# A change to a kernel

A Trainium2 kernel in raw Bass for eight cores. Each change is traced through the code before it is run; then its result is given, and at the end why.

## The inputs

From the reference program:

~~~python
D_MODEL = 1024
BATCH = 16
SEQ = 2048
DEPTH = 1
D_FF = 2816
N_HEADS = 8
QK_NOPE_DIM = 64
QK_ROPE_DIM = 32
QK_HEAD_DIM = QK_NOPE_DIM + QK_ROPE_DIM
V_HEAD_DIM = 64
Q_LORA_RANK = 384
KV_LORA_RANK = 256
CONV_DIM = 1024
CONV_WIDTH = 3
ROPE_THETA = 10000.0
Q_BLOCK = 128
NORM_EPS = 1e-6
ATTN_OUT_DIM = N_HEADS * V_HEAD_DIM
N_BRANCHES = 2
IN_SIZES = (Q_LORA_RANK, KV_LORA_RANK, QK_ROPE_DIM, CONV_DIM, CONV_DIM, CONV_DIM, D_MODEL, D_MODEL)
IN_DIM = sum(IN_SIZES)
IN_SPLITS = tuple(int(s) for s in np.cumsum(IN_SIZES)[:-1])
kernel_name = "hybrid_mla_shortconv_macaron_block"
def setup_inputs(seed: int = 0) -> dict:
    key = jax.random.key(seed)
    ks = jax.random.split(key, 32)
    def w(k, shape, fan_in):
        return jax.random.normal(k, shape, jnp.float32) * fan_in ** -0.5
    def gain(k, n):
        return 1.0 + 0.02 * jax.random.normal(k, (n,), jnp.float32)
    positions = jnp.broadcast_to(jnp.arange(SEQ, dtype=jnp.int32)[None, :], (BATCH, SEQ))
    return {
        "x": jax.random.normal(ks[0], (BATCH, SEQ, D_MODEL), jnp.float32),
        "positions": positions,
        "ffn1_norm": gain(ks[1], D_MODEL),
        "ffn1_w_gate": w(ks[2], (D_MODEL, D_FF), D_MODEL),
        "ffn1_w_up": w(ks[3], (D_MODEL, D_FF), D_MODEL),
        "ffn1_w_down": w(ks[4], (D_FF, D_MODEL), D_FF),
        "mix_norm": gain(ks[5], D_MODEL),
        "w_in": w(ks[6], (D_MODEL, IN_DIM), D_MODEL),
        "gate_bias": 0.01 * jax.random.normal(ks[7], (N_BRANCHES * D_MODEL,), jnp.float32),
        "q_a_norm": gain(ks[8], Q_LORA_RANK),
        "w_uq": w(ks[9], (Q_LORA_RANK, N_HEADS * QK_HEAD_DIM), Q_LORA_RANK),
        "kv_a_norm": gain(ks[10], KV_LORA_RANK),
        "w_uk": w(ks[11], (KV_LORA_RANK, N_HEADS * QK_NOPE_DIM), KV_LORA_RANK),
        "w_uv": w(ks[12], (KV_LORA_RANK, N_HEADS * V_HEAD_DIM), KV_LORA_RANK),
        "q_head_norm": gain(ks[13], QK_HEAD_DIM),
        "k_head_norm": gain(ks[14], QK_HEAD_DIM),
        "w_proj_attn": w(ks[15], (ATTN_OUT_DIM, D_MODEL), ATTN_OUT_DIM),
        "conv_w": w(ks[16], (CONV_WIDTH, CONV_DIM), CONV_WIDTH),
        "w_proj_conv": w(ks[17], (CONV_DIM, D_MODEL), CONV_DIM),
        "w_out": w(ks[18], (D_MODEL, D_MODEL), D_MODEL),
        "ffn2_norm": gain(ks[19], D_MODEL),
        "ffn2_w_gate": w(ks[20], (D_MODEL, D_FF), D_MODEL),
        "ffn2_w_up": w(ks[21], (D_MODEL, D_FF), D_MODEL),
        "ffn2_w_down": w(ks[22], (D_FF, D_MODEL), D_FF),
    }
~~~

## The kernel

This version passes the check below. Parts that the changes do not touch are left out, as marked.

~~~python
import math
import numpy as np
import concourse.bass as bass
import concourse.mybir as mybir
from concourse.bass_utils import run_bass_kernel_spmd
F32 = mybir.dt.float32
BF16 = mybir.dt.bfloat16
I32 = mybir.dt.int32
AF = mybir.ActivationFunctionType
ALU = mybir.AluOpType
AX = mybir.AxisListType
NCORES = 8
S = 2048
D = 1024
DFF = 2816
NH = 8
# ... lines 17 to 19 left out
TOK = 4096
G = 512
TPG = G // 128
NG = TOK // G
GPS = S // G
NTILE = TOK // 128
NFC = DFF // 128
# ... lines 27 to 38 left out
NPAR = 552
# ... lines 40 to 46 stand in the diff
    pl = []
    for c in range(NFC):
        pl.append((f"0gu{c}", 2 * 8 * 128))
    pl.append(("0wd", NFC * 1024))
# ... lines 51 to 58 left out
    for hf in range(2):
# ... lines 60 to 71 left out
def pack_weights(inp):
    f32 = np.float32
    def kt(w):
        w = np.asarray(w, f32)
        K, N = w.shape
# ... lines 77 to 91 left out
        lo, hi = c * 128, (c + 1) * 128
# ... lines 93 to 96 left out
    for hf in range(2):
# ... lines 98 to 111 left out
    half = 16
# ... lines 113 to 126 left out
NTK = 118
CONV, MERGE = 48, 104
# ... lines 129 to 137 stand in the diff
KFIRST = [0]
for _g in range(NG):
    KFIRST.append(KFIRST[-1] + NH * (4 * (_g % GPS) + 4))
def is_diag(k):
    g, h, kt = STEPS[k]
    return kt >= 4 * (g % GPS)
# ... lines 144 to 173 stand in the diff
ORD = [(c, j) for c in range(NFC) for j in range(2)]
# ... lines 175 to 179 left out
def piece_name(i):
# ... lines 181 to 187 stand in the diff
    if i < 24:
        return g * NTK + 2 * i + 1
# ... lines 190 to 193 left out
def build_program():
# ... lines 195 to 207 left out
    h2_d = nc.dram_tensor("h2", [TOK, D], BF16, kind="Internal").ap()
# ... lines 209 to 215 left out
    def sb(name, shape, dt):
        n = sizes[dt]
        for v in shape[1:]:
            n *= v
        at = place["o"]
        place["o"] = at + (n + 31) // 32 * 32
        assert at + n <= END, (name, at + n, END)
        return nc.alloc_sbuf_tensor_at(name, shape, dt, offset=at)
# ... lines 224 to 226 left out
    trib = sb("trib", [128, 128], BF16)
# ... lines 228 to 236 left out
    sto = sb("sto", [128, 4, 4], F32)
# ... lines 238 to 270 left out
    wl = sb("wl", [128, 8, 672], BF16)
    wu = sb("wu", [128, 4352], BF16)
    latn = sb("latn", [128, 640], BF16)
# ... lines 274 to 282 left out
    hM = []
# ... lines 284 to 295 left out
    KT, Vc = [], []
# ... lines 297 to 302 left out
    rK = [sb(f"rK{i}", [128, GPS * TPG, NH], F32) for i in range(2)]
    pt = [sb(f"pt{i}", [128, G], BF16) for i in range(4)]
# ... lines 305 to 311 left out
    at(U + 52.25)
    cvT = sb("cvT", [128, 8, G], BF16)
    atT.append(sb("atT1", [128, 4, G], BF16))
    mg = sb("mg", [128, 8, G], BF16)
# ... lines 316 to 322 stand in the diff
    par0 = sb("par0", [128, NPAR - P_TRI], F32)
# ... lines 324 to 326 left out
    tB = sb("tB", [128, NTILE, 16], F32)
# ... lines 328 to 330 left out
    tS = sb("tS", [128, NTILE, 2, 16], F32)
# ... lines 332 to 334 left out
    def bank(i):
        return pb[i // 2][:, (i % 2) * 512:(i % 2) * 512 + 512]
    def sem(n):
        return nc.alloc_semaphore(n)
    def sems(n, k):
        return [nc.alloc_semaphore(f"{n}{i}") for i in range(k)]
    l_par, l_set, l_gain, l_cs = sem("l_par"), sem("l_set"), sem("l_gain"), sem("l_cs")
    l_xin, l_xr, l_gu, l_wd = sems("l_xin", 3), sems("l_xr", 3), sems("l_gu", NGU), sems("l_wd", 6)
# ... lines 343 to 349 stand in the diff
    p_sb, p_yb, p_sa, p_ya, p_o = sem("p_sb"), sem("p_yb"), sem("p_sa"), sem("p_ya"), sem("p_o")
    a_silu, a_xsq, a_msq, a_sin = sem("a_silu"), sem("a_xsq"), sem("a_msq"), sem("a_sin")
    a_lsq, a_sqq, a_sqk, a_V, a_exp = sem("a_lsq"), sem("a_sqq"), sem("a_sqk"), sem("a_V"), sem("a_exp")
    a_zb, a_zs, a_tanh, a_osq = sem("a_zb"), sem("a_zs"), sem("a_tanh"), sem("a_osq")
    v_id, v_xn, v_hT, v_mul, v_res, v_ho = sem("v_id"), sem("v_xn"), sem("v_hT"), sem("v_mul"), sem("v_res"), sem("v_ho")
    v_late, v_wu, v_lcp, v_qg, v_redq, v_redk = sem("v_late"), sem("v_wu"), sem("v_lcp"), sem("v_qg"), sem("v_redq"), sem("v_redk")
    v_kf, v_qf, v_aq, v_ub, v_st, v_cv = sem("v_kf"), sem("v_qf"), sem("v_aq"), sem("v_ub"), sem("v_st"), sem("v_cv")
    v_tg, v_x2, v_hn = sem("v_tg"), sem("v_x2"), sem("v_hn")
    g_mh, g_rrx, g_rrm, g_rro, g_set = sem("g_mh"), sem("g_rrx"), sem("g_rrm"), sem("g_rro"), sem("g_set")
    g_rl, g_kr, g_rh, g_rK, g_rq = sem("g_rl"), sem("g_kr"), sem("g_rh"), sem("g_rK"), sem("g_rq")
    g_mask, g_uh, g_carry, g_mg = sem("g_mask"), sem("g_uh"), sem("g_carry"), sem("g_mg")
    AT, QS = attention_ticks(), qkv_ticks()
    NLATE = 23
    def stages(t):
        return QS[t] if 0 <= t < len(QS) else []
# ... lines 365 to 375 left out
    def pair_of(f, p):
        return (p + 2 * f) % 4
    def evicted(nb):
        g, i = divmod(nb, 64)
        if i < 24:
# ... lines 381 to 387 stand in the diff
        if i < 24:
# ... lines 389 to 395 stand in the diff
    def lat_banks(gt):
        return (6, 7)
    def qk_banks(gt):
        return (4, 5) if gt < 4 else (6, 7)
    def q_view(gt):
        return pb[qk_banks(gt)[0] // 2][:].rearrange("p (b x) -> p b x", b=2)[:, :, 0:384].rearrange("p b (h d) -> p b h d", h=4)
    def tensor_program(e):
        def first(t, bk):
            e.wait_ge(v_xn, t + 1)
            tv = bank(bk).bitcast(BF16).rearrange("p (k m) -> p k m", k=8)
# ... lines 406 to 441 stand in the diff
                    i = e.matmul(bank(b_)[:, 0:384], lhsT=ltT[gt % 2][:, j, :], rhs=wqv[:, j, h_ * 384:h_ * 384 + 384], start=(j == 0), stop=(j == 2))
            i.then_inc(p_q, 1)
        def keys_values(gt):
            b0, b1 = qk_banks(gt)
# ... lines 446 to 450 left out
        def score(k):
# ... lines 452 to 459 left out
            if k == 1:
                e.wait_ge(v_kf, 4)
                e.wait_ge(a_sqk, 4)
                e.wait_ge(a_V, 4)
            if h == 0 and kt == 0:
                e.wait_ge(l_qT, 16 * 4 * (g + 1))
            if h == 0 and kt >= 4 * qb:
# ... lines 467 to 478 stand in the diff
                e.wait_ge(v_aq, 2 * (g * NH + h))
            js = [j for j in range(j0, 4) if not is_diag(k) or j > j0] + ([j0] if is_diag(k) else [])
# ... lines 481 to 487 stand in the diff
            w = rng[m % RING][:, 0:last * 128].rearrange("p (k m) -> p k m", k=last)
            if k0 == 0:
                e.wait_ge(l_rng[m % RING], 16 * (m // RING + 1))
                if nb >= 3:
                    e.wait_ge(*evicted(nb - 3))
                else:
                    e.wait_ge(v_res, 61 + nb)
            for k in range(k0, k1):
                i = e.matmul(bank(nb % 3), lhsT=w[:, k, :], rhs=rhs(k), start=(k == 0), stop=(k == last - 1))
            if k1 == last:
                i.then_inc(done, 1)
        def dense(t):
            g, d = divmod(t, NTK)
            h_, a_ = hM[g % 2], atT[g % 2]
            if d < CONV:
                c, r = divmod(d, 6)
                i = 3 * c + r // 2
                half(g, 64 * g + i, 64 * g + i, lambda k: h_[:, k, :], 4 * (r % 2), 4 * (r % 2) + 4, 8, (p_xc, p_gc, p_gb)[r // 2])
                return
# ... lines 507 to 519 stand in the diff
                        e.wait_ge(v_cv, 8 * g + 7)
                        half(g, 64 * g + i, 64 * g + i, lambda k: cvT[:, k, :], 6, 7, 8, p_yb)
                        e.wait_ge(v_cv, 8 * g + 8)
                        half(g, 64 * g + i, 64 * g + i, lambda k: cvT[:, k, :], 7, 8, 8, p_yb)
# ... lines 524 to 545 left out
        def gate_up(f, s, p):
# ... lines 547 to 560 left out
            for a, done in ((0, p_g), (1, p_u)):
                if p >= 4:
# ... lines 563 to 569 stand in the diff
                i.then_inc(done, 1)
        def down(f, s, b):
            F = FF[f]
            tt, hf = divmod(b, 2)
# ... lines 574 to 581 stand in the diff
                if s == 0 and b == 0 and k % 4 == 0:
                    e.wait_ge(l_wd[k // 4], 16 * (f + 1))
                i = e.matmul(bank(bk), lhsT=F["actT"][:, j, k, u * 128:(u + 1) * 128], rhs=F["wd"][:, k, hf * 512:(hf + 1) * 512],
# ... lines 585 to 592 stand in the diff
                keys_values(gt)
# ... lines 594 to 610 left out
        for t in range(TEND):
            dense(t)
            for what, gt in stages(t):
                stage(what, gt)
            for what, k in AT[t]:
# ... lines 616 to 622 stand in the diff
            for b in range(16):
                down(1, s, b)
    def scalar_program(e):
# ... lines 626 to 646 left out
        def silu(f, s, p):
            q = f * 176 + s * 44 + p
            e.wait_ge(p_g, q + 1)
            if q >= 2:
                e.wait_ge(v_mul, q - 1)
            e.activation(out=FF[f]["sg"][q % 2][:], in_=bank(2 * pair_of(f, p)), func=AF.Silu).then_inc(a_silu, 1)
        def copy_w1(f, c):
            n = 22 + c
            e.wait_ge(l_gu[n % 7], landed_gu(f, n))
            e.wait_ge(v_mul, f * 176 + 44 + 2 * c + 2)
# ... lines 657 to 671 stand in the diff
            e.activation(out=junk[:, 0:256], in_=bank(bb)[:, 0:256], func=AF.Square, scale=1.0 / math.sqrt(float(KVL)),
                         accum_out=ssl[:, p, 1:2]).then_inc(a_lsq, 1)
            e.wait_ge(a_lsq, 3 * gt + 2)
            e.activation(out=junk[:, 0:32], in_=bank(bb)[:, 256:288], func=AF.Square, scale=1.0 / math.sqrt(float(DQK)),
                         accum_out=ssl[:, p, 2:3]).then_inc(a_lsq, 1)
        def query_square(gt):
            e.wait_ge(p_q, gt + 1)
            if gt:
                e.wait_ge(v_redk, gt)
# ... lines 681 to 687 stand in the diff
            e.wait_ge(g_rl, 4 * gt + 3)
            e.wait_ge(g_set, 1 if st // 4 == 0 else 6)
            if gt >= 16:
# ... lines 691 to 696 stand in the diff
        def exponent(k):
# ... lines 698 to 710 stand in the diff
            if n >= NZ:
                e.wait_ge(v_cv, n - NZ + 1)
            e.activation(out=zb[n % NZ][:], in_=bank(block_bank(n, 0)), func=AF.Copy).then_inc(a_zb, 1)
# ... lines 714 to 718 left out
        def gate(n, which):
            q = 2 * n + which
            col = (n % 8) + (8 if which == 0 else 0)
            e.wait_ge((p_sb, p_sa)[which], n + 1)
            if q >= NTG:
                e.wait_ge(g_mg, (q - NTG) // 2 + 1)
            if n >= 8 and n % 8 == 0 and which == 0:
                e.wait_ge(a_osq, n)
            if n == 0 and which == 0:
                e.wait_ge(v_ho, 32)
# ... lines 729 to 735 stand in the diff
            i = 2 * (t % 3) + hf
# ... lines 737 to 739 left out
            elif n:
                e.wait_ge(a_osq, n)
            if t >= 4:
# ... lines 743 to 754 stand in the diff
            x_square(t)
        for s in range(NSB):
            for p in range(44):
                c, j = order_of(0, s)[p]
# ... lines 759 to 767 stand in the diff
                    x_square(8 * s + 8 + XNORM[c])
            for b in range(16):
                if s < NSB - 1 and b in XDOWN:
                    x_square(8 * s + 8 + XDOWN[b])
                if b % 2 == 0 and b:
# ... lines 773 to 778 stand in the diff
            if t < TEND and d < CONV:
# ... lines 780 to 782 left out
                if r == 4:
# ... lines 784 to 797 stand in the diff
# ... lines 798 to 805 left out
    def merge_bank(n, kind):
        return (64 * (n // 8) + 24 + 4 * (n % 8) + kind) % 3
    def vector_program(e):
# ... lines 809 to 870 left out
        def late_angle(i):
            two_pi = 2.0 * math.pi
            c1 = 6.28125
            n = 11 + 6 * i
            if i:
                e.wait_ge(a_sin, 1)
            e.wait_ge(v_late, n)
            e.tensor_scalar(out=tB[:], in0=tA[:], scalar1=0.5 * math.pi * i, scalar2=None, op0=ALU.add).then_inc(v_late, 1)
            e.wait_ge(v_late, n + 1)
            e.tensor_scalar(out=tI[:], in0=tB[:], scalar1=1.0 / two_pi, scalar2=None, op0=ALU.mult).then_inc(v_late, 1)
            e.wait_ge(v_late, n + 2)
            e.tensor_copy(out=tC[:], in_=tI[:]).then_inc(v_late, 1)
            e.wait_ge(v_late, n + 3)
            e.scalar_tensor_tensor(out=tB[:], in0=tC[:], scalar=-c1, in1=tB[:], op0=ALU.mult, op1=ALU.add).then_inc(v_late, 1)
            e.wait_ge(v_late, n + 4)
            e.scalar_tensor_tensor(out=tB[:], in0=tC[:], scalar=c1 - two_pi, in1=tB[:], op0=ALU.mult, op1=ALU.add).then_inc(v_late, 1)
            e.wait_ge(v_late, n + 5)
            e.tensor_scalar(out=tB[:], in0=tB[:], scalar1=-3.1415925, scalar2=3.1415925, op0=ALU.max, op1=ALU.min).then_inc(v_late, 1)
        def scaled_weight(j):
            lo, hi = (j * 768, j * 768 + 768) if j < 3 else (2304 + (j - 3) * 1024, 2304 + (j - 2) * 1024)
            e.wait_ge(l_stg[j % 2], 16 * (j // 2 + 1))
# ... lines 892 to 905 stand in the diff
# ... lines 906 to 959 left out
        def conv_tail(n):
# ... lines 961 to 963 left out
            e.scalar_tensor_tensor(out=zb[q][:], in0=ub[q][:, 1:513], scalar=par[:, w0 + 1:w0 + 2], in1=zb[q][:], op0=ALU.mult,
                                   op1=ALU.add).then_inc(v_st, 1)
            e.wait_ge(v_st, 2 * n + 1)
            e.scalar_tensor_tensor(out=zb[q][:], in0=ub[q][:, 2:514], scalar=par[:, w0 + 2:w0 + 3], in1=zb[q][:], op0=ALU.mult,
# ... lines 968 to 973 stand in the diff
        def gated(n, which):
# ... lines 975 to 981 stand in the diff
            i = 2 * (t % 3) + hf
            e.wait_ge(p_o, 2 * t + hf + 1)
            e.wait_ge(l_xa[i], 16 * (t // 3 + 1))
            e.scalar_tensor_tensor(out=xa[i][:], in0=bank((64 * g + 56 + 2 * tt + hf) % 3), scalar=0.5, in1=xa[i][:], op0=ALU.mult,
# ... lines 986 to 999 stand in the diff
                key_copy(gt)
# ... lines 1001 to 1013 left out
        for s in range(NSB):
            for p in range(44):
# ... lines 1016 to 1021 left out
                if s == 0 and p == 1:
                    x_turned(6, 6)
# ... lines 1024 to 1035 stand in the diff
                    scaled_weight(c - 2)
# ... lines 1037 to 1051 left out
        for t in range(TMAX):
# ... lines 1053 to 1059 left out
            elif t < TEND and d < MERGE:
# ... lines 1061 to 1068 stand in the diff
                    out_add(4 * (t0 // NTK) + tt, hf)
                t0 = t - MERGE - OEND[(tt, 1)] - 3
                if hf == 1 and t0 >= 0 and t0 % NTK == 0 and t0 // NTK < NG:
                    out_norm(4 * (t0 // NTK) + tt)
            for what, gt in stages(t):
                stage(what, gt)
# ... lines 1075 to 1080 stand in the diff
                if what == "Q":
                    query_final(gt)
            for what, k in AT[t]:
                g, h, kt = STEPS[k]
# ... lines 1085 to 1091 left out
    def gpsimd_program(e):
# ... lines 1093 to 1218 left out
        def key_power(gt):
            e.wait_ge(g_rK, 3 * gt + 1)
            e.tensor_tensor(out=rK[gt // 16][:, gt % 16, :], in0=ssh[:, gt % 2, 8:16], in1=mh[:, 0:8], op=ALU.pow).then_inc(g_rK, 1)
        def key_scale(gt):
            kv = rK[gt // 16][:, gt % 16, :]
            e.wait_ge(g_rK, 3 * gt + 2)
            e.tensor_scalar(out=kv, in0=kv, scalar1=1.0 / math.sqrt(DQK), scalar2=None, op0=ALU.mult).then_inc(g_rK, 1)
        def mask(k):
# ... lines 1227 to 1233 stand in the diff
                e.wait_ge(v_cv, n - NZ + 1)
# ... lines 1235 to 1274 left out
        for s in range(NSB):
# ... lines 1276 to 1292 left out
            if s == NSB - 1:
                e.wait_ge(p_u, 176)
                e.memset(Vc[0][:, :, :, 64:65], 1.0).then_inc(g_set, 1)
                e.memset(qf[:], 0.0).then_inc(g_set, 1)
                e.memset(kf[:], 0.0).then_inc(g_set, 1)
            for b in range(16):
                if s < NSB - 1 and b in XDOWN:
                    x_power(8 * s + 8 + XDOWN[b])
# ... lines 1301 to 1307 stand in the diff
                        key_turned(gt, 0)
                        key_turned(gt, 1)
                    if what == "Q":
# ... lines 1311 to 1323 left out
        for t in range(TMAX):
# ... lines 1325 to 1338 left out
            for tt in range(TPG):
# ... lines 1340 to 1357 stand in the diff
                    if what == "Q":
                        query_turn(gt, part)
            for what, gt in stages(t - 4):
                if what == "Q":
                    query_mean(gt)
# ... lines 1363 to 1375 stand in the diff
                if t == 6 * NTK + 60 + 4 * q:
                    e.wait_ge(p_kv, 64)
                    load_gu(1, q)
            if t == 6 * NTK + 106:
                e.wait_ge(v_qf, 32)
                e.wait_ge(a_sqk, 32)
# ... lines 1382 to 1394 left out
    def sync_program(e):
# ... lines 1396 to 1408 left out
        def x_again(f, t):
# ... lines 1410 to 1417 left out
            if t >= 3:
# ... lines 1419 to 1424 stand in the diff
        def x1_store(t):
# ... lines 1426 to 1486 left out
        def x1_load(t, hf):
# ... lines 1488 to 1493 left out
            if t >= 3:
                e.wait_ge(l_x2[i], 16 * (t // 3))
                e.wait_ge(v_hn, 2 * (t - 2))
            e.dma_start(out=xa[i][:], in_=x1_d[t * 128:(t + 1) * 128, cols]).then_inc(l_xa[i], 16)
        def x2_store(t, hf):
            i = 2 * (t % 3) + hf
            cols = slice(hf * 512, hf * 512 + 512)
            e.wait_ge(v_x2, 2 * t + hf + 1)
# ... lines 1502 to 1511 stand in the diff
                e.wait_ge(v_redk, 32)
            if g == 1:
                e.wait_ge(p_S, KFIRST[7])
            if g == 2:
                e.wait_ge(p_ya, 64)
# ... lines 1517 to 1538 left out
        for s in range(NSB):
            for p in range(44):
# ... lines 1541 to 1548 left out
                if s == 0 and c == 4:
                    e.wait_ge(v_mul, 10)
# ... lines 1551 to 1553 left out
                if s < NSB - 1 and c in XLOAD:
                    e.wait_ge(v_mul, 44 * s + p)
# ... lines 1556 to 1562 stand in the diff
                    e.wait_ge(v_mul, 44 * s + p)
# ... lines 1564 to 1576 left out
            for b in range(16):
# ... lines 1578 to 1584 left out
                if b % 2 == 1 and b > 1:
                    hm_store(t - 1)
                    if b // 2 - 1 + 3 < 8:
# ... lines 1588 to 1594 stand in the diff
# ... lines 1595 to 1599 left out
        for tt in range(TPG):
# ... lines 1601 to 1603 left out
        for t in range(TMAX):
# ... lines 1605 to 1617 left out
            if t < TEND and d in (84, 86, 88):
                tile = 4 * g + (d - 84) // 2
# ... lines 1620 to 1627 stand in the diff
                if what == "Q":
                    query_turn(gt)
            for ga in range(NG):
# ... lines 1631 to 1707 left out
~~~

## The check

Each version is built for the chip and then run in the instruction-level simulator with its race detector on. The run must end, and the outputs must be finite and agree with the reference within bounds. A version can fail by a data race, a semaphore race, a deadlock, NaN or inf, wrong values, a read of memory that it has not written, or a refusal by the build. The simulator fills memory that was never written with NaN and refuses most reads of bytes that still belong to an earlier tile. The race detector takes semaphore waits and drains, with what follows from them, as order. Queue order serves between TensorE's matmuls and transposes, except in the row-tile case below; on another engine it does not order a compute instruction's write after an earlier compute instruction's read, whatever the distance. It also counts as data races, when nothing orders them, two engines on one PSUM bank and 32-partition quadrant, reads included; two matmuls from different row tiles of one tiling mode into one bank and quadrant; and two Pool instructions in which different Q7 cores both read or both write the same 16 partitions, the cores being counted from each operand's start partition. A wait on an engine's compute instruction covers its earlier compute instructions. Most reads of SBUF or PSUM bytes last written under another tensor's name are refused, padding included.

## Change 1, to the kernel above

~~~diff
--- before.py
+++ after.py
@@ -40,7 +40,7 @@
 NPK = 64
 RING = 10
 NGU = 7
-WDC = (8, 11, 14, 16, 18, 20)
+WDC = (5, 8, 11, 13, 15, 17)
 NTG = 3
 NZ = 3
 def weight_plan():
@@ -129,9 +129,11 @@
 OUTP = (((0, 0, 0, 6),), ((0, 1, 0, 6),), ((1, 0, 0, 6),), ((0, 0, 6, 8), (0, 1, 6, 8)), ((1, 0, 6, 8), (1, 1, 0, 4)), ((1, 1, 4, 8),),
         ((2, 0, 0, 4),), ((2, 0, 4, 8),), ((2, 1, 0, 4),), ((2, 1, 4, 8),), ((3, 0, 0, 4),), ((3, 0, 4, 8),), ((3, 1, 0, 4),), ((3, 1, 4, 8),))
 OEND = {(tt, hf): o for o, parts in enumerate(OUTP) for tt, hf, k0, k1 in parts if k1 == 8}
-ATT = ((2, 42), (64, NTK + 16), (NTK + 52, 2 * NTK + 36), (2 * NTK + 52, 3 * NTK + 40), (3 * NTK + 92, 4 * NTK + 36),
-       (4 * NTK + 52, 5 * NTK + 16), (5 * NTK + 52, 6 * NTK + 36), (6 * NTK + 52, 7 * NTK + 40))
-QKV = (None, 10, NTK - 2, 2 * NTK - 2, 3 * NTK + 38, 4 * NTK - 2, 5 * NTK - 2, 6 * NTK - 2)
+ATT = ((2, 38), (66, NTK + 16), (NTK + 54, 2 * NTK + 36), (2 * NTK + 56, 3 * NTK + 40), (3 * NTK + 99, 4 * NTK + 36),
+       (4 * NTK + 54, 5 * NTK + 16), (5 * NTK + 54, 6 * NTK + 36), (6 * NTK + 56, 7 * NTK + 39))
+LAT_AT, QUERY_AT, KEY_AT = (0, 8, 18, 28), (12, 22, 32, 41), (15, 25, 35, 44)
+QKV = (None, 8, NTK - 5, 2 * NTK - 5, 3 * NTK + 38, 4 * NTK - 5, 5 * NTK - 5, 6 * NTK - 5)
+FULL, STEP_PE, STEP_ACT = 86, 34, 70
 TEND = NG * NTK
 TMAX = TEND + 16
 STEPS = [(g, h, kt) for g in range(NG) for h in range(NH) for kt in range(4 * (g % GPS) + 4)]
@@ -144,30 +146,73 @@
 MASKS = [0]
 for _k in range(len(STEPS)):
     MASKS.append(MASKS[-1] + (1 if is_diag(_k) else 0))
+def side_work():
+    pe, act = [FULL] * TMAX, [0] * TMAX
+    for t in range(TEND):
+        d = t % NTK
+        if d < CONV:
+            act[t] += (0, 60, 0, 0, 72, 0)[d % 6]
+        elif d < MERGE:
+            act[t] += (0, 69, 0, 69, 0, 0, 0)[(d - CONV) % 7]
+        else:
+            act[t] += 82 * len([1 for _, _, _, k1 in OUTP[d - MERGE] if k1 == 8])
+    for t, work in enumerate(qkv_ticks()):
+        for what, _ in work:
+            pe[t] += {"A": 129, "B": 97, "Q": 97, "K": 87}[what]
+            act[t] += {"A": 69, "B": 100, "Q": 81, "K": 137}[what]
+    return pe, act
+def dealt(g, t0, t1, pe, act):
+    n = KFIRST[g + 1] - KFIRST[g]
+    lo, hi = 0.0, 4.0
+    for _ in range(40):
+        a = (lo + hi) / 2
+        room = sum(a * pe[t] - act[t] for t in range(t0, t1)) / (STEP_ACT - a * STEP_PE)
+        lo, hi = (a, hi) if room < n else (lo, a)
+        if STEP_ACT <= hi * STEP_PE:
+            hi = STEP_ACT / STEP_PE - 0.01
+    ticks, room, done = [], 0.0, 0
+    for t in range(t0, t1):
+        room += (hi * pe[t] - act[t]) / (STEP_ACT - hi * STEP_PE)
+        while done < min(n, int(room + 0.5)):
+            ticks.append(t)
+            done += 1
+    return ticks + [t1 - 1] * (n - done)
 def attention_ticks():
     at = [[] for _ in range(TMAX)]
+    pe, act = side_work()
     for g, (t0, t1) in enumerate(ATT):
         n = KFIRST[g + 1] - KFIRST[g]
-        for i in range(n):
-            t = t0 + i * (t1 - t0) // n
-            at[t].append(("S", KFIRST[g] + i))
+        ticks = dealt(g, t0, t1, pe, act)
+        late = []
+        for i in range(n + 3):
+            t = ticks[i] if i < n else t1 + i - n
+            if late and t > late[0]:
+                at[late[0] + 1] += [("V", k) for k in late[1:]]
+                late = []
+            if i < n:
+                at[t].append(("S", KFIRST[g] + i))
             if i >= 3:
-                at[t].append(("V", KFIRST[g] + i - 3))
-        for i in range(3):
-            at[t1 + i].append(("V", KFIRST[g] + n - 3 + i))
+                k = KFIRST[g] + i - 3
+                if STEPS[k][2] == 0 and k > KFIRST[g]:
+                    late = [t, k]
+                elif late:
+                    late.append(k)
+                else:
+                    at[t].append(("V", k))
     return at
 def qkv_ticks():
-    st = [[] for _ in range(TMAX + 24)]
+    st = [[] for _ in range(TMAX + 64)]
     for g in range(1, NG):
         for tt in range(TPG):
-            gt, t0 = g * TPG + tt, QKV[g] + 11 * tt
-            st[t0].append(("L", gt))
-            st[t0 + 7].append(("Q", gt))
-            st[t0 + 9].append(("K", gt))
+            gt = g * TPG + tt
+            st[QKV[g] + LAT_AT[tt]].append(("A", gt))
+            st[QKV[g] + LAT_AT[tt] + 1].append(("B", gt))
+            st[QKV[g] + QUERY_AT[tt]].append(("Q", gt))
+            st[QKV[g] + KEY_AT[tt]].append(("K", gt))
     return st
 PRO = {}
 for _t in range(TPG):
-    PRO[3 * _t + 1] = PRO.get(3 * _t + 1, []) + [("L", _t)]
+    PRO[3 * _t + 1] = PRO.get(3 * _t + 1, []) + [("A", _t), ("B", _t)]
     PRO[3 * _t + 3] = [("Q", _t)]
     PRO[3 * _t + 4] = [("K", _t)]
 ORD0 = [(c, 0) for c in range(5)] + [(c, 1) for c in range(5)] + [(c, j) for c in range(5, NFC) for j in range(2)]
@@ -181,7 +226,7 @@
     if i < 24:
         return ("xc", "gc", "gb")[i % 3] + str(i // 3)
     if i < 56:
-        return ("sb", "yb", "sa", "ya")[i % 4] + str((i - 24) // 4)
+        return ("sb", "sa", "yb", "ya")[i % 4] + str((i - 24) // 4)
     return f"wo{(i - 56) // 4}{i % 4}"
 def piece_end(m):
     g, i = divmod(m, 64)
@@ -316,7 +361,7 @@
     tg = [sb(f"tg{i}", [128, G], F32) for i in range(NTG)]
     xa = [sb(f"xa{i}", [128, G], F32) for i in range(6)]
     aq = sb("aq", [128, TPG, 512], BF16)
-    hq = sb("hq", [128, D], BF16)
+    pt += [sb(f"pt{i}", [128, G], BF16) for i in (4, 5)]
     rpb = sb("rpb", [128, 256], F32)
     rpa = SQ[:, 512:768]
     at(153)
@@ -343,7 +388,7 @@
     l_hT, l_h2T, l_stg, l_wl = sems("l_hT", 3), sems("l_h2T", 3), sems("l_stg", 2), sem("l_wl")
     l_w1, l_cast, l_x1, l_hm, l_out = sems("l_w1", 4), sems("l_cast", 4), sems("l_x1", 3), sems("l_hm", 2), sems("l_out", 4)
     l_rng, l_hM, l_csT, l_ltT, l_kT, l_qT = sems("l_rng", RING), sems("l_hM", 4), sem("l_csT"), sem("l_ltT"), sem("l_kT"), sem("l_qT")
-    l_aT, l_xa, l_x2, l_h2 = sems("l_aT", 4), sems("l_xa", 6), sems("l_x2", 6), sem("l_h2")
+    l_aT, l_xa, l_x2, l_h2 = sems("l_aT", 4), sems("l_xa", 6), sems("l_x2", 6), sems("l_h2", 4)
     p_T, p_g, p_u, p_dn = sem("p_T"), sem("p_g"), sem("p_u"), sem("p_dn")
     p_LA, p_LB, p_q, p_kv, p_S, p_AV = sem("p_LA"), sem("p_LB"), sem("p_q"), sem("p_kv"), sem("p_S"), sem("p_AV")
     p_xc, p_gc, p_gb = sem("p_xc"), sem("p_gc"), sem("p_gb")
@@ -381,7 +426,7 @@
             return ((a_zb, 8 * g + i // 3 + 1), (v_ub, 8 * g + i // 3 + 1), (v_cv, 8 * g + i // 3 + 1))[i % 3]
         if i < 56:
             n = 8 * g + (i - 24) // 4
-            return ((a_tanh, 2 * n + 1), (v_tg, 2 * n + 1), (a_tanh, 2 * n + 2), (v_tg, 2 * n + 2))[i % 4]
+            return ((a_tanh, 2 * n + 1), (a_tanh, 2 * n + 2), (v_tg, 2 * n + 1), (v_tg, 2 * n + 2))[i % 4]
         return (v_x2, 8 * g + i - 55)
     def piece_done(m):
         g, i = divmod(m, 64)
@@ -389,7 +434,7 @@
             return ((p_xc, 8 * g + i // 3 + 1), (p_gc, 8 * g + i // 3 + 1), (p_gb, 8 * g + i // 3 + 1))[i % 3]
         if i < 56:
             n = 8 * g + (i - 24) // 4
-            return ((p_sb, n + 1), (p_yb, n + 1), (p_sa, n + 1), (p_ya, n + 1))[i % 4]
+            return ((p_sb, n + 1), (p_sa, n + 1), (p_yb, n + 1), (p_ya, n + 1))[i % 4]
         return (p_o, 8 * g + 7 + (i - 56) // 4)
     wqv = wu[:, 0:2304].rearrange("p (k n) -> p k n", k=3)
     wkv = wu[:, 2304:4352].rearrange("p (k n) -> p k n", k=2)
@@ -406,36 +451,38 @@
             for k in range(7):
                 e.transpose(out=tv[:, k, :], in_=xn[t % 3][:, k * 128:(k + 1) * 128], identity=idb[:])
             e.transpose(out=tv[:, 7, :], in_=xn[t % 3][:, 896:1024], identity=idb[:]).then_inc(p_T, 1)
-        def lat(gt):
+        def lat(gt, part):
             g, tt = divmod(gt, TPG)
             ba, bb = lat_banks(gt)
             cols = slice(tt * 128, tt * 128 + 128)
-            if gt == 0:
+            if gt == 0 and part == 0:
                 e.wait_ge(l_wl, 16)
                 e.wait_ge(v_mul, 176)
-            e.wait_ge(l_hM[tt], 16 * (g + 1))
-            if 1 <= gt <= 4:
-                e.wait_ge(v_lcp, 3 * gt)
-                e.wait_ge(a_lsq, 3 * gt)
-            if gt > 4:
-                e.wait_ge(v_kf, gt)
-                e.wait_ge(a_V, gt)
-                e.wait_ge(a_sqk, gt)
-            for b_, n0, n1, done in ((ba, 0, 384, p_LA), (bb, 384, 672, p_LB)):
-                for k in range(7):
-                    e.matmul(bank(b_)[:, 0:n1 - n0], lhsT=hM[g % 2][:, k, cols], rhs=wl[:, k, n0:n1], start=(k == 0), stop=False)
-                e.matmul(bank(b_)[:, 0:n1 - n0], lhsT=hM[g % 2][:, 7, cols], rhs=wl[:, 7, n0:n1], start=False, stop=True).then_inc(done, 1)
+            if part == 0:
+                e.wait_ge(l_hM[tt], 16 * (g + 1))
+            if 1 <= gt <= 4 or tt == 1:
+                e.wait_ge(v_lcp, 3 * gt - (2 if part == 0 else 0))
+                e.wait_ge(a_lsq, 3 * gt - (2 if part == 0 else 0))
+            elif gt > 4:
+                done = gt if tt == 0 else gt - 1
+                e.wait_ge(v_kf, done)
+                e.wait_ge(a_V, done)
+                e.wait_ge(a_sqk, done)
+            b_, n0, n1, done = ((ba, 0, 384, p_LA), (bb, 384, 672, p_LB))[part]
+            for k in range(7):
+                e.matmul(bank(b_)[:, 0:n1 - n0], lhsT=hM[g % 2][:, k, cols], rhs=wl[:, k, n0:n1], start=(k == 0), stop=False)
+            e.matmul(bank(b_)[:, 0:n1 - n0], lhsT=hM[g % 2][:, 7, cols], rhs=wl[:, 7, n0:n1], start=False, stop=True).then_inc(done, 1)
         def queries(gt):
             b0, b1 = qk_banks(gt)
             if gt == 0:
                 e.wait_ge(v_wu, 5)
-            if gt < 4:
+            if 0 < gt < 4 or gt % 4 == 3:
                 e.wait_ge(v_kf, gt)
                 e.wait_ge(a_V, gt)
                 e.wait_ge(a_sqk, gt)
-            else:
-                e.wait_ge(v_lcp, 3 * gt + 3)
-                e.wait_ge(a_lsq, 3 * gt + 3)
+            elif gt:
+                e.wait_ge(v_lcp, 3 * gt + 6)
+                e.wait_ge(a_lsq, 3 * gt + 6)
             e.wait_ge(l_ltT, 16 * (gt + 1))
             for h_, b_ in ((0, b0), (1, b1)):
                 for j in range(3):
@@ -467,12 +514,13 @@
                 e.wait_ge(l_kT, 16 * ((g - qb) * TPG + kt + 1))
             e.matmul(bank(3 + k % 2)[:, 0:n].rearrange("p (a b) -> p a b", b=128), lhsT=KT[kt // 4][0:96, kt % 4, h, :],
                      rhs=QT[g % 2][0:96, j0:4, h, :], start=True, stop=True).then_inc(p_S, 1)
-        def weigh(k):
+        def weigh(k, waits_exp):
             g, h, kt = STEPS[k]
             qb = g % GPS
             j0 = max(0, kt - 4 * qb)
             O = bank(5).rearrange("p (j d) -> p j d", j=4)
-            e.wait_ge(a_exp, k + 1)
+            if waits_exp:
+                e.wait_ge(a_exp, k + 1)
             if h == 0 and kt >= 4 * qb:
                 e.wait_ge(a_V, (g - qb) * TPG + kt + 1)
             if kt == 0 and g * NH + h > 0:
@@ -481,7 +529,7 @@
             for j in js:
                 if is_diag(k) and j == j0:
                     e.wait_ge(g_mask, MASKS[k + 1])
-                i = e.matmul(O[:, j, 0:65], lhsT=pt[k % 4][:, (j - j0) * 128:(j - j0 + 1) * 128], rhs=Vc[kt // 4][:, kt % 4, h, :],
+                i = e.matmul(O[:, j, 0:65], lhsT=pt[k % 6][:, (j - j0) * 128:(j - j0 + 1) * 128], rhs=Vc[kt // 4][:, kt % 4, h, :],
                              start=(kt == 0 and j == js[0]), stop=(kt == 4 * qb + j), skip_group_check=True)
             i.then_inc(p_AV, 1)
         def half(g, nb, m, rhs, k0, k1, last, done):
@@ -507,13 +555,13 @@
             if d < MERGE:
                 c, r = divmod(d - CONV, 7)
                 i = 24 + 4 * c + r // 2
-                if r in (0, 1, 4, 5):
-                    half(g, 64 * g + i, 64 * g + i, lambda k: h_[:, k, :], 4 * (r % 2), 4 * (r % 2) + 4, 8, (p_sb, None, p_sa)[r // 2])
-                elif r == 2:
+                if r < 4:
+                    half(g, 64 * g + i, 64 * g + i, lambda k: h_[:, k, :], 4 * (r % 2), 4 * (r % 2) + 4, 8, (p_sb, p_sa)[r // 2])
+                elif r == 4:
                     if c == 0:
                         e.wait_ge(v_cv, 8 * g + 4)
                     half(g, 64 * g + i, 64 * g + i, lambda k: cvT[:, k, :], 0, 4, 8, p_yb)
-                elif r == 3:
+                elif r == 5:
                     if c == 0:
                         e.wait_ge(v_cv, 8 * g + 6)
                         half(g, 64 * g + i, 64 * g + i, lambda k: cvT[:, k, :], 4, 6, 8, p_yb)
@@ -563,7 +611,9 @@
                     e.wait_ge(a_silu if a == 0 else v_mul, q - 3)
                 elif s > 0:
                     e.wait_ge(v_res, f * 64 + (s - 1) * 16 + 8 + 2 * pr + a + 1)
-                elif f == 1:
+                elif f == 1 and p == 0:
+                    e.wait_ge(*((a_exp, len(STEPS)) if a == 0 else (v_aq, 2 * NH * NG)))
+                elif f == 1 and p > 1:
                     e.wait_ge(v_x2, 64)
                 for k in range(8):
                     i = e.matmul(bank(2 * pr + a), lhsT=F["gu"][n % 7][:, a, k, :], rhs=F["hT"][g % 3][:, k, :], start=(k == 0), stop=(k == 7))
@@ -574,8 +624,8 @@
             j, u = divmod(tt, 4)
             last = f == 0 and s == NSB - 1
             bk = b % 4 if last else b % 8
-            if b == 0:
-                e.wait_ge(v_mul, f * 176 + s * 44 + 44)
+            if b in (0, 6):
+                e.wait_ge(v_mul, f * 176 + s * 44 + (43 if b == 0 else 44))
             if b >= (4 if last else 8):
                 e.wait_ge(v_res, f * 64 + s * 16 + b - (3 if last else 7))
             for k in range(NFC):
@@ -585,8 +635,10 @@
                              start=(k == 0), stop=(k == NFC - 1))
             i.then_inc(p_dn, 1)
         def stage(what, gt):
-            if what == "L":
-                lat(gt)
+            if what == "A":
+                lat(gt, 0)
+            elif what == "B":
+                lat(gt, 1)
             elif what == "Q":
                 queries(gt)
             else:
@@ -616,7 +668,7 @@
                 if what == "S":
                     score(k)
                 else:
-                    weigh(k)
+                    weigh(k, ATT[STEPS[k][0]][1] <= t)
         for s in range(NSB):
             for p in range(44):
                 gate_up(1, s, p)
@@ -657,15 +709,20 @@
             if c >= 4 or f == 1:
                 e.wait_ge(l_w1[c % 4], stored_w1(f, c) - 16)
             e.dma_start(out=w1_d[f, c], in_=FF[f]["gu"][n % 7][:].rearrange("p a k m -> p (a k m)")).then_inc(l_w1[c % 4], 16)
-        def lat_squares(gt):
+        def lat_square(gt):
             p = gt % 2
             ba, bb = lat_banks(gt)
+            if gt:
+                e.wait_ge(a_lsq, 3 * gt)
             if gt >= 2:
                 e.wait_ge(g_rl, 4 * (gt - 1))
             e.wait_ge(p_LA, gt + 1)
             e.wait_ge(v_lcp, 3 * gt + 1)
             e.activation(out=junk[:, 0:384], in_=bank(ba)[:, 0:384], func=AF.Square, scale=1.0 / math.sqrt(float(QL)),
                          accum_out=ssl[:, p, 0:1]).then_inc(a_lsq, 1)
+        def lat_squares(gt):
+            p = gt % 2
+            ba, bb = lat_banks(gt)
             e.wait_ge(p_LB, gt + 1)
             e.wait_ge(v_lcp, 3 * gt + 3)
             e.wait_ge(a_lsq, 3 * gt + 1)
@@ -681,7 +738,7 @@
                 e.wait_ge(g_rq, 4 * gt)
             e.activation(out=SQ[:].rearrange("p (b h d) -> p b h d", b=2, h=4), in_=q_view(gt), func=AF.Square,
                          scale=1.0 / math.sqrt(float(DQK))).then_inc(a_sqq, 1)
-        def value_key(gt):
+        def value(gt):
             p, st = gt % 2, gt % 16
             b0, b1 = qk_banks(gt)
             e.wait_ge(p_kv, 2 * gt + 2)
@@ -691,6 +748,9 @@
                 e.wait_ge(p_AV, KFIRST[4])
             e.activation(out=Vc[st // 4][:, st % 4, :, 0:64], in_=bank(b1).rearrange("p (h d) -> p h d", h=8), func=AF.Copy,
                          scale=rl[:, p, 1:2]).then_inc(a_V, 1)
+        def key_square(gt):
+            p = gt % 2
+            b0, b1 = qk_banks(gt)
             e.wait_ge(v_redq, gt + 1)
             e.wait_ge(v_kf, gt + 1)
             e.activation(out=SQ[:, 0:512], in_=bank(b0), func=AF.Square, scale=rl[:, p, 1:2]).then_inc(a_sqk, 1)
@@ -698,13 +758,13 @@
             g, h, kt = STEPS[k]
             n = 512 - 128 * max(0, kt - 4 * (g % GPS))
             e.wait_ge(p_S, k + 1)
-            if k >= 4:
-                e.wait_ge(p_AV, k - 3)
+            if k >= 6:
+                e.wait_ge(p_AV, k - 5)
             if k == 0:
                 e.wait_ge(v_late, 9)
             if h == 0 and is_diag(k):
                 e.wait_ge(g_rK, 3 * ((g // GPS) * 16 + kt + 1))
-            e.activation(out=pt[k % 4][:, 0:n], in_=bank(3 + k % 2)[:, 0:n], func=AF.Exp, scale=rK[g // GPS][:, kt, h:h + 1],
+            e.activation(out=pt[k % 6][:, 0:n], in_=bank(3 + k % 2)[:, 0:n], func=AF.Exp, scale=rK[g // GPS][:, kt, h:h + 1],
                          bias=negM[:]).then_inc(a_exp, 1)
         def conv_copy(n):
             e.wait_ge(p_xc, n + 1)
@@ -729,7 +789,7 @@
                 e.wait_ge(l_x1[0], 16 * 11)
                 e.wait_ge(l_x1[1], 16 * 11)
                 e.wait_ge(l_hm[0], 16 * 16)
-            e.activation(out=tg[q % NTG][:], in_=bank(merge_bank(n, 2 * which)), func=AF.Tanh, scale=0.5,
+            e.activation(out=tg[q % NTG][:], in_=bank(merge_bank(n, which)), func=AF.Tanh, scale=0.5,
                          bias=hb[:, col:col + 1]).then_inc(a_tanh, 1)
         def out_square(t, hf):
             n = 2 * t + hf
@@ -743,12 +803,14 @@
                 e.wait_ge(g_rro, 2 * (t - 3))
             e.activation(out=tg[0][:], in_=xa[i][:], func=AF.Square, scale=1.0 / 32.0, accum_out=sto[:, t % 4, hf:hf + 1]).then_inc(a_osq, 1)
         def stage(what, gt):
-            if what == "L":
+            if what == "A":
+                lat_square(gt)
+            elif what == "B":
                 lat_squares(gt)
             elif what == "Q":
                 query_square(gt)
             else:
-                value_key(gt)
+                value(gt)
         e.wait_ge(g_mh, 1)
         e.activation(out=gt4[:, 0:1], in_=mh[:, 0:1], func=AF.Silu)
         for t in range(6):
@@ -759,9 +821,9 @@
                 silu(0, s, p)
                 if s == 0 and p < 2:
                     x_square(6 + p)
-                if s == 0 and j == 1 and c in (11, 13):
-                    e.wait_ge(v_late, 17 if c == 11 else NLATE)
-                    e.activation(out=tS[:, :, (c - 11) // 2, :], in_=tB[:], func=AF.Sin).then_inc(a_sin, 1)
+                if s == 0 and j == 1 and c in (9, 11):
+                    e.wait_ge(v_late, 17 if c == 9 else NLATE)
+                    e.activation(out=tS[:, :, (c - 9) // 2, :], in_=tB[:], func=AF.Sin).then_inc(a_sin, 1)
                 if s == 1 and j == 1:
                     copy_w1(0, c)
                 if s < NSB - 1 and j == 1 and c in XNORM:
@@ -773,6 +835,8 @@
                     m_square(8 * s + b // 2 - 1)
                 for what, gt in PRO.get(b, []) if s == NSB - 1 else []:
                     stage(what, gt)
+                    if what == "K":
+                        key_square(gt)
             m_square(8 * s + 7)
         for t in range(TMAX):
             g, d = divmod(t, NTK)
@@ -784,14 +848,20 @@
                     conv_scale(8 * g + c)
             elif t < TEND and d < MERGE:
                 c, r = divmod(d - CONV, 7)
-                if r in (1, 5):
-                    gate(8 * g + c, r // 4)
+                if r in (1, 3):
+                    gate(8 * g + c, r // 2)
             for tt, hf in OEND:
-                o = OEND[(tt, hf)] + 1
+                o = OEND[(tt, hf)] + 2
                 if 0 <= t - o and (t - o - MERGE) % NTK == 0 and (t - o - MERGE) // NTK in range(NG):
                     out_square(4 * ((t - o - MERGE) // NTK) + tt, hf)
+            for what, gt in stages(t - 1):
+                if what == "K":
+                    key_square(gt)
+                if what in "AB":
+                    stage(what, gt)
             for what, gt in stages(t):
-                stage(what, gt)
+                if what in "QK":
+                    stage(what, gt)
             for what, k in AT[t]:
                 if what == "S":
                     exponent(k)
@@ -892,14 +962,16 @@
             e.tensor_scalar(out=wu[:, lo:hi], in0=stg[j % 2][:, 0:hi - lo], scalar1=par[:, P_GL + j:P_GL + j + 1], scalar2=None,
                             op0=ALU.mult).then_inc(v_wu, 1)
         def lat_copies(gt):
-            p = gt % 2
             ba, bb = lat_banks(gt)
             if gt:
                 e.wait_ge(l_ltT, 16 * gt)
+            e.wait_ge(p_LA, gt + 1)
+            e.tensor_copy(out=latn[:, 0:384], in_=bank(ba)[:, 0:384]).then_inc(v_lcp, 1)
+        def lat_copy(gt):
+            p = gt % 2
+            ba, bb = lat_banks(gt)
             if gt >= 2:
                 e.wait_ge(g_kr, 4 * (gt - 2) + 2)
-            e.wait_ge(p_LA, gt + 1)
-            e.tensor_copy(out=latn[:, 0:384], in_=bank(ba)[:, 0:384]).then_inc(v_lcp, 1)
             e.wait_ge(p_LB, gt + 1)
             e.tensor_copy(out=latn[:, 384:640], in_=bank(bb)[:, 0:256]).then_inc(v_lcp, 1)
             e.tensor_tensor(out=krb[:, p, :], in0=bank(bb)[:, 256:288], in1=par[:, P_GKR:P_GKR + 32], op=ALU.mult).then_inc(v_lcp, 1)
@@ -968,6 +1040,8 @@
                                    op1=ALU.add).then_inc(v_st, 1)
             e.wait_ge(v_st, 2 * n + 2)
             e.wait_ge(p_gb, n + 1)
+            if n >= 8 and c % 2 == 0:
+                e.wait_ge(l_h2[c // 2], 16 * (n // 8))
             if c == 0 and n:
                 e.wait_ge(p_yb, n)
             e.tensor_tensor(out=cvT[:, c, :], in0=bank(block_bank(n, 2)), in1=zb[q][:], op=ALU.mult).then_inc(v_cv, 1)
@@ -975,7 +1049,7 @@
             q = 2 * n + which
             e.wait_ge(a_tanh, q + 1)
             e.wait_ge((p_yb, p_ya)[which], n + 1)
-            e.scalar_tensor_tensor(out=tg[q % NTG][:], in0=tg[q % NTG][:], scalar=1.0, in1=bank(merge_bank(n, 2 * which + 1)), op0=ALU.add,
+            e.scalar_tensor_tensor(out=tg[q % NTG][:], in0=tg[q % NTG][:], scalar=1.0, in1=bank(merge_bank(n, 2 + which)), op0=ALU.add,
                                    op1=ALU.mult).then_inc(v_tg, 1)
         def out_add(t, hf):
             g, tt = divmod(t, 4)
@@ -986,14 +1060,14 @@
                                    op1=ALU.add).then_inc(v_x2, 1)
         def out_norm(t):
             e.wait_ge(g_rro, 2 * t + 2)
-            if t:
-                e.wait_ge(l_h2, 16 * t)
             for hf in range(2):
-                e.scalar_tensor_tensor(out=hq[:, hf * 512:hf * 512 + 512], in0=xa[2 * (t % 3) + hf][:], scalar=sto[:, t % 4, 2:3],
+                e.scalar_tensor_tensor(out=cvT[:, 2 * (t % 4) + hf, :], in0=xa[2 * (t % 3) + hf][:], scalar=sto[:, t % 4, 2:3],
                                        in1=gain2[:, hf * 512:hf * 512 + 512], op0=ALU.mult, op1=ALU.mult).then_inc(v_hn, 1)
         def stage(what, gt):
-            if what == "L":
+            if what == "A":
                 lat_copies(gt)
+            elif what == "B":
+                lat_copy(gt)
             elif what == "Q":
                 query_gain(gt)
             else:
@@ -1024,12 +1098,12 @@
                     x_scale(7)
                 if s == 0 and p == 2:
                     x_turned(7, 7)
-                if s == 0 and j == 1 and c == 8:
+                if s == 0 and j == 1 and c == 6:
                     late_consts()
-                if s == 0 and j == 1 and c == 9:
+                if s == 0 and j == 1 and c == 7:
                     late_bound()
-                if s == 0 and j == 1 and c in (10, 12):
-                    late_angle((c - 10) // 2)
+                if s == 0 and j == 1 and c in (8, 10):
+                    late_angle((c - 8) // 2)
                 if s < NSB - 1 and j == 1 and c in XNORM:
                     x_scale(8 * s + 8 + XNORM[c])
                 if s == NSB - 1 and j == 1 and c in (2, 3, 4, 5, 6):
@@ -1061,8 +1135,8 @@
                 c, r = divmod(d - CONV, 7)
                 if r == 0 and c == 0:
                     conv_tail(8 * g + 7)
-                if r in (3, 6):
-                    gated(8 * g + c, (r - 3) // 3)
+                if r in (5, 6):
+                    gated(8 * g + c, r - 5)
             for tt, hf in OEND:
                 t0 = t - MERGE - OEND[(tt, hf)]
                 if t0 >= 0 and t0 % NTK == 0 and t0 // NTK < NG:
@@ -1075,6 +1149,7 @@
             for what, gt in stages(t - 1):
                 if what == "Q":
                     query_sums(gt)
+            for what, gt in stages(t - 2):
                 if what == "K":
                     key_sums(gt)
             for what, gt in stages(t - 8):
@@ -1227,7 +1302,7 @@
             if MASKS[k] == 0:
                 e.wait_ge(v_late, 1)
             e.wait_ge(a_exp, k + 1)
-            e.tensor_tensor(out=pt[k % 4][:, 0:128], in0=pt[k % 4][:, 0:128], in1=trib[:], op=ALU.mult).then_inc(g_mask, 1)
+            e.tensor_tensor(out=pt[k % 6][:, 0:128], in0=pt[k % 6][:, 0:128], in1=trib[:], op=ALU.mult).then_inc(g_mask, 1)
         def conv_head(n):
             q, c = n % NZ, n % 8
             if n >= NZ:
@@ -1301,7 +1376,7 @@
                 if b % 2 == 0 and b:
                     m_power(8 * s + b // 2 - 1)
                 for what, gt in PRO.get(b, []) if s == NSB - 1 else []:
-                    if what == "L":
+                    if what == "B":
                         lat_scales(gt)
                         lat_power(gt)
                         key_turn(gt)
@@ -1340,18 +1415,18 @@
                 t0 = t - MERGE - OEND[(tt, 1)] - 2
                 if t0 >= 0 and t0 % NTK == 0 and t0 // NTK < NG:
                     o_power(4 * (t0 // NTK) + tt)
-            for what, gt in stages(t - 1):
-                if what == "L":
+            for what, gt in stages(t - 2):
+                if what == "B":
                     lat_scales(gt)
             for what, gt in stages(t - 3):
-                if what == "L":
+                if what == "B":
                     lat_power(gt)
-            for what, gt in stages(t - 4):
-                if what == "L":
+            for what, gt in stages(t + 1):
+                if what == "K":
                     key_turn(gt)
             for half in range(2):
-                for what, gt in stages(t - 6 - half):
-                    if what == "L":
+                for what, gt in stages(t - half):
+                    if what == "K":
                         key_turned(gt, half)
             for part in range(3):
                 for what, gt in stages(t - 2 - part):
@@ -1363,13 +1438,13 @@
             for what, gt in stages(t - 5):
                 if what == "Q":
                     query_power(gt)
-            for what, gt in stages(t - 4):
+            for what, gt in stages(t - 5):
                 if what == "K":
                     key_mean(gt)
-            for what, gt in stages(t - 5):
+            for what, gt in stages(t - 6):
                 if what == "K":
                     key_power(gt)
-            for what, gt in stages(t - 6):
+            for what, gt in stages(t - 7):
                 if what == "K":
                     key_scale(gt)
             for q in range(5):
@@ -1419,6 +1494,9 @@
                 e.wait_ge(l_out[t % 3], 16 * (t // 3))
             else:
                 e.wait_ge(p_ya, 64)
+                if t == 0:
+                    for tt in range(TPG):
+                        e.wait_ge(l_h2[tt], 16 * NG)
                 for hf in range(2):
                     e.wait_ge(l_x2[2 * (t % 3) + hf], 16 * (t // 3 + 1))
             e.dma_start(out=FF[1]["xr"][t % 3][:], in_=x2_d[t * 128:(t + 1) * 128, :]).then_inc(l_xr[t % 3], 16)
@@ -1502,10 +1580,10 @@
             e.dma_start(out=x2_d[t * 128:(t + 1) * 128, cols], in_=xa[i][:]).then_inc(l_x2[i], 16)
         def h2_store(t):
             e.wait_ge(v_hn, 2 * t + 2)
-            e.dma_start(out=h2_d[t * 128:(t + 1) * 128, :], in_=hq[:]).then_inc(l_h2, 16)
+            e.dma_start(out=h2_d[t * 128:(t + 1) * 128, :], in_=cvT[:, 2 * (t % 4):2 * (t % 4) + 2, :].rearrange("p a n -> p (a n)")).then_inc(l_h2[t % 4], 16)
         def h2_load(g, tt):
             t = g * TPG + tt
-            e.wait_ge(l_h2, 16 * (t + 1))
+            e.wait_ge(l_h2[tt], 16 * (g + 1))
             if g == 0:
                 e.wait_ge(p_ya, 56)
                 e.wait_ge(v_qf, 32)
@@ -1556,7 +1634,7 @@
                     x_next(8 * s + 8 + XLOAD[c])
                 if s < NSB - 1 and c - 1 in XNORM:
                     x_turn(8 * s + 8 + XNORM[c - 1])
-                if s == 0 and c == 14:
+                if s == 0 and c == 12:
                     e.wait_ge(a_sin, 2)
                     e.dma_start(out=cs_d[:, :], in_=tS[:].rearrange("p t a f -> p (t a f)")).then_inc(l_cs, 16)
                 if c in (15, 17, 19):
@@ -1588,7 +1666,7 @@
                         x_again(0, t + 2)
                 if s == NSB - 1:
                     for what, gt in PRO.get(b, []):
-                        if what == "L":
+                        if what == "B":
                             lat_turn(gt)
                         if what == "K":
                             key_turn(gt)
@@ -1620,8 +1698,9 @@
                 x1_load(tile, 0)
                 x1_load(tile, 1)
             for what, gt in stages(t - 1):
-                if what == "L":
+                if what == "B":
                     lat_turn(gt)
+            for what, gt in stages(t - 2):
                 if what == "K":
                     key_turn(gt)
             for what, gt in stages(t - 9):
~~~

### Trace

1. Hunks in order.
 - `WDC`, and later the XNORM-neighbour ticks (c 9/11, 6, 7, 8/10, 12): load and late-constant positions shift two or three chunks earlier.
 - `ATT`, `QKV`, `side_work`, `dealt`, `attention_ticks`, `qkv_ticks`: new S/V placement, V deferred around kt == 0, stage L split into A and B.
 - `piece_name`, `evicted`, `piece_done`, `merge_bank(n, which)`: merge pieces ordered sb, sa, yb, ya.
 - `hq` removed, `pt` grows to 6 slots, `l_h2` becomes four semaphores.
 - `lat(gt, part)`, `queries`: waits rearranged on banks 6/7 and 4/5.
 - `weigh(k, waits_exp)`: the a_exp wait becomes conditional.
 - `dense`: new r mapping.
 - `gate_up`: f == 1 entry waits changed.
 - `down`: wait on v_mul split between b == 0 and b == 6.
 - ACT: `lat_square`, `value`, `key_square` split, exp ring 6, out_square one tick later.
 - DVE: `lat_copy` split, cvT waits on l_h2, out_norm writes cvT.
 - Pool and SP: the same stages moved, h2_store reads cvT.

2. Merge order. Pieces i = 24..27 become sb, sa, yb, ya. `gate` reads `merge_bank(n, which)`, kinds 0 and 1; `gated` reads kinds 2 and 3. `evicted` gives (a_tanh 2n+1, a_tanh 2n+2, v_tg 2n+1, v_tg 2n+2). For n = 0, sa is nb 25, bank 1; its tanh is a_tanh 2. All four tables agree. Closed.

3. Does `weigh` without a_exp read pt before exp writes it? V(k) is listed after S(k+3) unless in the tail. Bank 3 + k%2 alternates, so score(k+3) reuses the bank of score(k+1), and exp(k+1) must precede it. The wait in `score` is in the left-out lines; from the bank reuse it would be a_exp >= k+2, covering V(k)'s k+1. Tail V entries have t >= t1, where `ATT[...][1] <= t` restores the wait. No fault is shown by printed lines.

4. Can the deferral of V deadlock? exp(k) waits `p_AV, k - 5`, so V(k-6). For a late start at index i, V(i-3) is held to the next tick. exp(i+3) needs it, and score(i+5) would need exp(i+3). A tick would have to hold S(i) through S(i+5), six steps. Group 3 has 128 steps over 292..394, 102 ticks. With a near 0.8, a plain tick gives about 69/43 = 1.6, and an A tick (172 - 69)/43 = 2.4. Six does not arise. A late start in the last tick is flushed into at[t1], before V(n-3). Closed.

5. cvT as h2 staging. out_norm(tile 4g+3) is at d = 104 + 13 + 3 = 120, which is d = 2 of the next group, before conv_tail of that group. conv_tail waits `l_h2[c // 2], 16 * (n // 8)` at even c: for n = 8 c = 0 it waits for tile 0's store. The yb matmuls that read cvT precede p_o in PE order, and out_norm follows p_o through v_x2, a_osq and g_rro. Closed.

6. gate_up f == 1. p = 0 has pair (0 + 2) % 4 = 2, banks 4 and 5: bank 4 held scores, covered by `(a_exp, len(STEPS))`; bank 5 held O, covered by `(v_aq, 2 * NH * NG)`. p = 1 has pair 3, banks 6 and 7, last read by key work; h2_load, which waits on v_qf 32 and v_redk 32, feeds hT before it. p = 2 onward waits v_x2. Nothing printed is broken here.

7. `down`: `if b in (0, 6): e.wait_ge(v_mul, f * 176 + s * 44 + (43 if b == 0 else 44))`. For data: in ORD p = 42 is (21, 0) and p = 43 is (21, 1). b = 0..7 give tt = 0..3, j = 0, so 43 covers the actT reads. j = 1 starts at b = 8, after the wait for 44. The data side closes.

8. Do the banks of p = 43 also remain safe until b = 6? `return (p + 2 * f) % 4`, and gate and up land in `bank(2 * pr + a)`. For f = 0: 43 % 4 = 3, banks 6 and 7. down uses `bk = b % 8`, first touching bank 6 at b = 6, where the wait stands. In the last f = 0 superblock, bk = b % 4 stays in 0..3, and lat(0) waits v_mul 176. Closed for f = 0.

9. For f = 1: (43 + 2) % 4 = 45 % 4 = 1, so the gate result of p = 43 is in bank 2 and the up result in bank 3. `last` is false for f = 1, so bk = b % 8: b = 2 writes bank 2 and b = 3 writes bank 3. The same mapping appears in gate_up's wait `(s - 1) * 16 + 8 + 2 * pr + a + 1`, which pairs bank 2 with b = 10.

10. What orders down(1, s, 2) after the readers of banks 2 and 3? The readers are silu(1, s, 43), `in_=bank(2 * pair_of(f, p))` on ACT after p_g, and the DVE multiply on bank 3 that raises v_mul to 44. PE's waits between gate_up p = 43 and b = 2 are v_mul 43 (with s = 0: 176 + 43 = 219) at b = 0, and l_wd at s == 0 b == 0 only. `if b >= (4 if last else 8)` is false at b = 2. v_mul 219 shows that silu 42 and multiply 42 ended, and says nothing of silu 43 on ACT. The down hunk and the kernel listing together print every line from `j, u` to the matmul, so no hidden wait lies there. Before the change b = 0 waited for 44 and covered both banks.

11. The PE write with start=True at b = 2 is therefore unordered with ACT's read of bank 2, and b = 3 with DVE's read of bank 3. The Trainium skill's PSUM page states that two engines on one bank and quadrant collide without arbitration. Two down groups of 22 matmuls lie between, so values may survive by timing, but no semaphore supplies the order.

12. Forecast: the steps on attention, cvT and merge show no break in the printed lines. The f = 1 down phase has an unordered PSUM reuse in every superblock, present on every schedule, since the wait for 44 arrives only at b = 6. The race detector is expected to report it on bank 2 or 3.

Verdict before the run: it fails with a data race (chance of passing: 5 in 100).

### Result

The version failed with a data race.

~~~text
PsumBankConflict: PSUM bank conflict (core 0): PE WRITE(pb1) and the earlier Activation READ(pb1) both use PSUM bank 2, partitions 0-31, and nothing orders them: the earlier instruction is Activation instruction #1461 and engine PE is only synchronized with Activation instructions through #1460.
Prior Instruction I-24454 : ACT Activation out=[dt.float32@sg2_1_96_set:[[512, 128], [1, 512]]] in=[dt.float32@pb1_set:[[1024, 128], [1, 512]], 0, 1, 0] func=ActivationFunctionType.Silu  update:S[a_silu]++1
Current Instruction I-15984 :  PE Matmult out=[dt.float32@pb1_set:[[1024, 128], [1, 512]]] in=[dt.bfloat16@wd2_98_set:[[22528, 128], [1, 512]], dt.bfloat16@actT2_97_set+128:[[22528, 128], [1, 128]]] start_tensor_calc=True stop_tensor_calc=False tile_size=(128, 128) tile_position=(0, 0) 
~~~

## Trying a fix

Steps 9 and 10 found this fault: the message's PE WRITE of bank 2 (`pb1`) is `down(1, s, 2)`, and the Activation READ into `sg2_1` is silu 43. For f = 1 the wait for 44 has to stand at b = 2; f = 0 may keep b = 6.

~~~diff
--- before.py
+++ after.py
@@ -625,5 +625,5 @@
             last = f == 0 and s == NSB - 1
             bk = b % 4 if last else b % 8
-            if b in (0, 6):
+            if b in (0, 2 if f == 1 else 6):
                 e.wait_ge(v_mul, f * 176 + s * 44 + (43 if b == 0 else 44))
             if b >= (4 if last else 8):
~~~

For f = 1, b = 0 and b = 1 write banks 0 and 1, whose last readers belong to p = 42 and are covered by 43. The wait for 44 now precedes banks 2 and 3, and covers silu 43 through the multiply that uses its result. It waits on work already issued, so no deadlock arises. f = 0 is unchanged. The remaining risk is a fault later in the second FFN that this stop hid. Chance of passing: 90 in 100.

The patched version passed the check.

The run confirms the count of 44 at b = 2 for f = 1, and that the early start at 43 may stay in both passes; the patched version was not run on a chip. It cures the fault with one count that covers the readers of banks 2 and 3 (the multiply itself reads bank 3, which is written one block later), and gives up only the f = 1 overlap of blocks 2 to 5 with the readers of p = 43. The printed code shows no second place to mend.

## Why change 1 failed

The rule that decides the case comes from the Trainium skill's PSUM page: two engines may not use one bank and quadrant unordered. Before the change, the wait for 44 at b = 0 stood ahead of every block and protected these lines in both passes. Block 6 is right only for f = 0.

On a chip the hazard exists, but 44 matmuls (b = 0 and 1) separate the accesses and ACT has usually read by then. Whether they would collide is not run.

The trace in hindsight. The forecast was right. Steps 9 and 10 decided it.

One false statement, in step 6: "p = 2 onward waits v_x2". `if p >= 4` is tested first and s > 0 next, so only p = 2 and 3 at s = 0 take that wait.

Step 3 rested on left-out lines of `score`. The patched version keeps every attention line of the change and passes, so no fault showed there, though the pass does not print that wait. Step 4's a near 0.8 was a guess: the printed `dealt` gives about 0.87 for group 3, so a plain tick gets about 1.85 steps and an A tick about 2.9, still short of six; the patched version ran to the end without a deadlock.

The bank 3 conflict of step 11 is the same fault, and the wait at b = 2 comes before b = 3 as well.

To carry over. When a wait that covered a whole PSUM hand-over is moved to a later block, compute for every pass which bank the last producer chunk uses, because a rotation such as `(p + 2 * f) % 4` changes the first block that overwrites it.
